# A change to a kernel

A Trainium2 kernel in Tile for eight cores. Each change is traced through the code before it is run; then its result is given, and at the end why.

## The inputs

From the reference program:

~~~python
D_MODEL = 1024
BATCH = 1
SEQ = 128
DEPTH = 1
DEC_BATCH = 1
DEC_SEQ = 1024
PAST_LEN = 128
GRID_W = 64
CHUNK = 128
D_G = 1024
G_HEADS = 8
G_DIM = D_G // G_HEADS
D_RNN = 1024
LRU_HEADS = 16
LRU_DIM = D_RNN // LRU_HEADS
CONV_W = 4
CONV_PAD_L = 2
LRU_C = 8.0
D_FF = 4 * D_MODEL
N_MOD = 6
EPS = 1e-6
SPLITS = [D_G, 2 * D_G, 2 * D_G + D_RNN, 2 * D_G + 2 * D_RNN, 2 * D_G + 2 * D_RNN + D_MODEL]
IN_COLS = 2 * D_G + 2 * D_RNN + 2 * D_MODEL
kernel_name = "hybrid_gmlp_rglru_diffusion_step"
_drawn_inputs = setup_float32
def setup_float32(seed: int = 0) -> dict:
    key = jax.random.key(0)
    ks = jax.random.split(key, 32)
    nrm = lambda k, s, sc: jax.random.normal(k, s, jnp.float32) * sc
    p_lam = jax.random.uniform(ks[20], (DEPTH, 2, D_RNN), jnp.float32, 0.9, 0.999)
    return {
        'x_prompt': nrm(ks[0], (BATCH, SEQ, D_MODEL), 1.0),
        'x_sample': nrm(ks[1], (DEC_BATCH, DEC_SEQ, D_MODEL), 1.0),
        'state_lru': nrm(ks[2], (DEC_BATCH, DEPTH, 2, D_RNN), 0.5),
        'c': nrm(ks[3], (DEC_BATCH, D_MODEL), 1.0),
        'c_ctx': nrm(ks[4], (D_MODEL,), 1.0),
        'w_ada': nrm(ks[5], (DEPTH, D_MODEL, N_MOD * D_MODEL), 0.5 * D_MODEL ** -0.5),
        'b_ada': nrm(ks[6], (DEPTH, N_MOD * D_MODEL), 0.01),
        'g_pre_mix': 1.0 + nrm(ks[7], (DEPTH, D_MODEL), 0.05),
        'g_post_mix': 1.0 + nrm(ks[8], (DEPTH, D_MODEL), 0.05),
        'g_pre_mlp': 1.0 + nrm(ks[9], (DEPTH, D_MODEL), 0.05),
        'g_post_mlp': 1.0 + nrm(ks[10], (DEPTH, D_MODEL), 0.05),
        'w_in': nrm(ks[11], (DEPTH, D_MODEL, IN_COLS), D_MODEL ** -0.5),
        'g_sgu': 1.0 + nrm(ks[12], (DEPTH, D_G), 0.05),
        'w_sp': nrm(ks[13], (DEPTH, G_HEADS, CHUNK, CHUNK), CHUNK ** -0.5),
        'b_sp': 1.0 + nrm(ks[14], (DEPTH, G_HEADS, CHUNK), 0.05),
        'conv_w': nrm(ks[15], (DEPTH, CONV_W, D_RNN), CONV_W ** -0.5),
        'conv_b': nrm(ks[16], (DEPTH, D_RNN), 0.01),
        'w_ra': nrm(ks[17], (DEPTH, 2, LRU_HEADS, LRU_DIM, LRU_DIM), LRU_DIM ** -0.5),
        'b_ra': nrm(ks[18], (DEPTH, 2, D_RNN), 0.1),
        'w_ri': nrm(ks[19], (DEPTH, 2, LRU_HEADS, LRU_DIM, LRU_DIM), LRU_DIM ** -0.5),
        'b_ri': nrm(ks[21], (DEPTH, 2, D_RNN), 0.1),
        'lam': jnp.log(p_lam) - jnp.log1p(-p_lam),
        'w_br_g': nrm(ks[22], (DEPTH, D_G, D_MODEL), D_G ** -0.5),
        'w_br_r': nrm(ks[23], (DEPTH, D_RNN, D_MODEL), D_RNN ** -0.5),
        'w_out': nrm(ks[24], (DEPTH, D_MODEL, D_MODEL), D_MODEL ** -0.5),
        'w_ff1': nrm(ks[25], (DEPTH, D_MODEL, D_FF), D_MODEL ** -0.5),
        'w_ff2': nrm(ks[26], (DEPTH, D_FF, D_MODEL), D_FF ** -0.5),
    }
def setup_float32(seed=0):
    import zlib
    import numpy as np
    out = dict(_drawn_inputs(seed))
    spreads = {}
    factors = {'state_lru': 7.429,
     'g_post_mix': 4.33,
     'g_pre_mlp': 3.628,
     'g_post_mlp': 4.108,
     'g_sgu': 7.947,
     'b_sp': 8.0,
     'b_ra': 2.868}
    for name, (base, spread) in spreads.items():
        noise = np.random.default_rng([zlib.crc32(name.encode()), seed]).standard_normal(out[name].shape)
        drawn = base * np.exp(spread * noise) if base else spread * noise
        out[name] = __import__('jax').numpy.asarray(drawn.astype(out[name].dtype))
    for name, factor in factors.items():
        out[name] = (out[name] * factor).astype(out[name].dtype)
    return out
def setup_inputs():
    return {k: jnp.asarray(v).astype(jnp.bfloat16) for k, v in setup_float32(0).items()}
~~~

## The kernel

This version passes the check below.

~~~python
from contextlib import ExitStack
from concourse import mybir, bass
from concourse.libnrt import PhysicalAddress, get_dma_mask_from_physical, logical_to_physical_core_id
from concourse.masks import make_identity
BF = mybir.dt.bfloat16
F32 = mybir.dt.float32
AF = mybir.ActivationFunctionType
OP = mybir.AluOpType
ET = mybir.EngineType
AX = ("core_a", "core_b", "hbm")
EPS = 1e-6
def input_shard_spec():
    return {
        "c": (None, AX),
        "c_ctx": (AX,),
        "w_ada": (None, AX, None),
        "state_lru": (None, None, None, AX),
        "g_sgu": (None, AX),
        "w_sp": (None, AX, None, None),
        "b_sp": (None, AX, None),
        "conv_w": (None, None, AX),
        "conv_b": (None, AX),
        "w_ra": (None, None, AX, None, None),
        "b_ra": (None, None, AX),
        "w_ri": (None, None, AX, None, None),
        "b_ri": (None, None, AX),
        "lam": (None, None, AX),
        "w_ff1": (None, None, "hbm"),
        "w_ff2": (None, "hbm", None),
    }
def kernel(tc, ins, outs):
    nc = tc.nc
    P = 128
    NO = 144
    NH = (64, 80)
    HL = ((0, 64), (64, 144))
    FL = ((0, 88), (88, 144))
    pid = nc.partition_id()
    SYNC = mybir.DependencyInfo(mybir.DependencyClass.Sync, mybir.DependencyReason.DATA)
    xp, xsamp = ins["x_prompt"][0], ins["x_sample"][0]
    out_p, out_s, out_st = outs[0][0], outs[1][0], outs[2][0, 0]
    with ExitStack() as es:
        cst = es.enter_context(tc.sbuf_pool(name="cst", bufs=1))
        big = es.enter_context(tc.sbuf_pool(name="big", bufs=1))
        ps = es.enter_context(tc.psum_pool(name="ps", bufs=1))
        def zbank(dt=F32, name="zb"):
            return ps.tile([P, 512 if dt == F32 else 1024], dt, name=name, tag="z", bufs=6)
        def sbank(shape, dt=F32, name="sbk"):
            return ps.tile(shape, dt, name=name, tag="s", bufs=2)
        sx_all = cst.tile([P, 8, 2], F32, name="sx_all")
        ss_all = cst.tile([P, 8, 9], F32, name="ss_all")
        ag_all = cst.tile([P, 8, 2, NO], BF, name="ag_all")
        yg_all = cst.tile([P, 8, NO], BF, name="yg_all")
        yr_all = cst.tile([P, 8, NO], BF, name="yr_all")
        h2p = [cst.tile([P, 8, n], BF, name=f"h2p{i}") for i, n in enumerate(NH)]
        fr = [cst.tile([P, 8, hi - lo], BF, name=f"fr{i}") for i, (lo, hi) in enumerate(FL)]
        st_all = cst.tile([2, 8, P], BF, name="st_all")
        tok_all = cst.tile([P, 8, 1], F32, name="tok_all")
        wbr2 = [big.tile([P, 8, 1024], BF, name=f"wb{i}") for i in range(2)]
        wbg, wbr = wbr2
        mod1_all = wbr[:, :, 0:64].bitcast(F32)
        mod2_all = wbr[:, :, 64:192].bitcast(F32)
        cc = es.enter_context(tc.collective(
            replica_groups=[list(range(8))], sems=16,
            shared_outs=[t[:] for t in (sx_all, ss_all, ag_all, yg_all, yr_all, *h2p, *fr, st_all, tok_all,
                                        *wbr2)]))
        sems = list(cc.sems)
        es.enter_context(tc.manual_schedule(engines={ET.PE, ET.Activation, ET.DVE, ET.Pool, ET.SP}))
        def allgather(dst, src, sem, pat="R p f -> S p R f"):
            inc = cc.remote_dma_broadcast_einops(dst[:], src[:], remote_sem=sem, repeat=pat)
            cc.wait_inc(sem, inc, acquire=[dst[:]])
        def alltoall(dst, src, sem, pat="R p S f -> S p R f"):
            inc = cc.remote_dma_broadcast_einops(dst[:], src[:], remote_sem=sem, rearrange=pat)
            cc.wait_inc(sem, inc, acquire=[dst[:]])
        def arms():
            for arm in tc.SwitchCoreId([ET.Pool], n=128):
                me = arm.logical % 8
                def target(r):
                    pd = logical_to_physical_core_id(arm.logical - me + r, arm.node_id_4 & 1, trn_type="TRN2")
                    pa = PhysicalAddress.from_phys(pd)
                    return dict(pid=pa.pnc, routing_id=pa.rid, dma_engine_mask=get_dma_mask_from_physical(arm.pa.phys, pd))
                yield me, target
        def to_partner(dst, src, sem):
            for me, target in arms():
                cc.remote_dma(dst[:], src, remote_sem=sem, **target(me ^ 1))
            cc.wait_inc(sem, 16, acquire=[dst[:]])
        chain = []
        def bigload(out, in_, depth=3, after=None):
            d = nc.sync.dma_start(out=out, in_=in_)
            if len(chain) >= depth:
                tc.add_manual_dep(d.ins, chain[-depth].ins.name, SYNC, reason="load depth")
            if after is not None:
                tc.add_manual_dep(d.ins, after.ins.name, SYNC, reason="leave the queues to the exchange")
            chain.append(d)
        U, V, XR, GR, GA, GB = range(6)
        rvc = cst.tile([4, P], BF, name="rvc")
        rvb = cst.tile([56, P], BF, name="rvb")
        rv2 = cst.tile([11, P], BF, name="rv2")
        rv3 = cst.tile([24, P], BF, name="rv3", tag="rvb")
        nc.sync.dma_start(out=rvc[0:1, :], in_=ins["c"][:, :])
        nc.scalar.dma_start(out=rvc[1:2, :], in_=ins["c_ctx"][:].rearrange("(k p) -> k p", p=P))
        nc.scalar.dma_start(out=rvc[2:4, :], in_=ins["lam"][0])
        wada = ins["w_ada"][0]
        ada1 = [big.tile([P, 1024], BF, name=f"ada1{m}", tag=f"w{6 + m}") for m in range(2)]
        for m in range(2):
            nc.sync.dma_start(out=ada1[m][:], in_=wada[:, 1024 * m:1024 * m + 1024])
        nc.scalar.dma_start(out=rvb[0:48, :], in_=ins["b_ada"][0].rearrange("(k p) -> k p", p=P))
        nc.scalar.dma_start(out=rvb[48:56, :], in_=ins["g_pre_mix"][0].rearrange("(k p) -> k p", p=P))
        xt = big.tile([P, 9, 1024], BF, name="xt", tag="xt")
        xo_row = big.tile([P, 1024], BF, name="xo_row", tag="th2")
        nc.sync.dma_start(out=xo_row[:], in_=xsamp[bass.ds(pid * 128, 128), :])
        XS = xsamp.rearrange("(i p) d -> p i d", p=P)
        wsrc = ins["w_in"][0].rearrange("(k p) n -> p k n", p=P)
        win = [big.tile([P, 8, P], BF, name=f"win{m}", tag=f"w{m}") for m in range(6)]
        def load_w(m):
            bigload(win[m][:], wsrc[:, :, bass.ds(pid * 128 + m * 1024, 128)])
        for i in range(6):
            bigload(xt[:, i], XS[:, i])
        load_w(XR)
        for i in range(6, 8):
            bigload(xt[:, i], XS[:, i])
        bigload(xt[:, 8], xp)
        load_w(V)
        xo_rowp = big.tile([16, 1024], BF, name="xo_rowp", tag="th3")
        bigload(xo_rowp[:], xp[bass.ds(pid * 16, 16), :])
        load_w(GA)
        ada2 = big.tile([P, 4096], BF, name="ada2", tag="ada2")
        load_w(U)
        for h in range(2):
            bigload(ada2[:, 2048 * h:2048 * h + 2048], wada[:, 2048 + 2048 * h:4096 + 2048 * h])
        load_w(GB)
        load_w(GR)
        for j, nm in enumerate(("g_post_mix", "g_pre_mlp", "g_post_mlp")):
            nc.sync.dma_start(out=rv3[8 * j:8 * j + 8, :], in_=ins[nm][0].rearrange("(k p) -> k p", p=P))
        def load_br(t, nm):
            src = ins[nm][0].rearrange("(k p) n -> p k n", p=P)
            for h in range(4):
                bigload(t[:, 2 * h:2 * h + 2], src[:, 2 * h:2 * h + 2])
        load_br(wbg, "w_br_g")
        wout = [big.tile([P, 1024], BF, name=f"wout{k}", tag=f"w{k}") for k in (6, 7)]
        ident = cst.tile([P, P], BF, name="ident")
        make_identity(nc, ident[:])
        ones = cst.tile([P, P], BF, name="ones")
        nc.vector.memset(ones[:], 1.0)
        mhalf = cst.tile([P, 16], F32, name="mhalf")
        nc.vector.memset(mhalf[:], -0.5)
        epst = cst.tile([P, 1], F32, name="epst")
        nc.vector.memset(epst[:], EPS)
        wblk = cst.tile([P, 4, P], BF, name="wblk")
        nc.vector.memset(wblk[:], 0.0)
        rowt = cst.tile([P, 256], BF, name="rowt")
        nc.vector.memset(rowt[:], 0.0)
        xrb = big.tile([P, 1158], BF, name="xrb", tag="xrb")
        nc.vector.memset(xrb[:, 0:2], 0.0)
        nc.vector.memset(xrb[:, 1026:1029], 0.0)
        nc.vector.memset(xrb[:, 1157:1158], 0.0)
        nc.gpsimd.dma_start(out=rv2[0:4, :], in_=ins["conv_w"][0])
        nc.gpsimd.dma_start(out=rv2[4:5, :], in_=ins["conv_b"][:, :])
        nc.gpsimd.dma_start(out=rv2[5:7, :], in_=ins["b_ra"][0])
        nc.gpsimd.dma_start(out=rv2[7:9, :], in_=ins["b_ri"][0])
        nc.gpsimd.dma_start(out=rv2[9:11, :], in_=ins["state_lru"][0, 0])
        warm = cst.tile([P, 1], F32, name="warm")
        tpc = sbank([P, 4], BF, "tpc")
        nc.tensor.transpose(tpc[:], rvc[:], ident[0:4, 0:4])
        v4 = cst.tile([P, 4], F32, name="v4")
        nc.vector.tensor_copy(v4[:], tpc[:])
        thc = cst.tile([P, 2], F32, name="thc")
        nc.scalar.activation(thc[:], v4[:, 0:2], AF.Tanh, scale=0.5)
        lam = v4[:, 2:4]
        sp = cst.tile([P, 8], F32, name="sp")
        nc.vector.tensor_scalar(sp[:, 0:2], lam, -1.0, None, OP.mult)
        tch = cst.tile([P, 2], F32, name="tch")
        nc.vector.scalar_tensor_tensor(tch[:], thc[:], 1.0, v4[:, 0:2], OP.add, OP.mult)
        nc.vector.tensor_tensor(sp[:, 2:4], lam, sp[:, 0:2], OP.min)
        scT = cst.tile([P, 2], BF, name="scT")
        nc.vector.tensor_scalar(scT[:], tch[:], 0.5, None, OP.mult)
        nc.scalar.activation(sp[:, 4:6], sp[:, 2:4], AF.Exp)
        nc.scalar.activation(sp[:, 6:8], sp[:, 4:6], AF.Ln, bias=1.0)
        tpb = sbank([P, 56], BF, "tpb")
        nc.tensor.transpose(tpb[:], rvb[:], ident[0:56, 0:56])
        v1 = cst.tile([P, 56], F32, name="v1")
        nc.vector.tensor_copy(v1[:], tpb[:])
        cs = cst.tile([P, 2], F32, name="cs")
        ncs = cst.tile([P, 2], F32, name="ncs")
        def modpart(w, n, dst):
            for t in range(n):
                nc.tensor.matmul(dst[:, 2 * t:2 * t + 2], lhsT=w(t), rhs=scT[:], start=True, stop=True, skip_group_check=True)
        pm1 = sbank([P, 32], name="pm1")
        modpart(lambda t: ada1[t // 8][:, 128 * (t % 8):128 * (t % 8) + 128], 16, pm1)
        m1p = cst.tile([P, 32], F32, name="m1p", tag="mp")
        nc.vector.tensor_copy(m1p[:], pm1[:])
        allgather(mod1_all, m1p, sems[0])
        ssx = cst.tile([P, 3], F32, name="ssx")
        rsx = cst.tile([P, 9], F32, name="rsx")
        junk = big.tile([P, 2, 1024], BF, name="junk", tag="L5")
        nc.scalar.activation(junk[:, 0, 0:512], xo_row[:, 0:512], AF.Square, accum_out=ssx[:, 0:1])
        nc.vector.scalar_tensor_tensor(junk[:, 1, 0:512], xo_row[:, 512:1024], 1.0, xo_row[:, 512:1024], OP.mult, OP.mult, accum_out=ssx[:, 1:2])
        allgather(sx_all, ssx[:, 0:2], sems[1])
        nc.scalar.activation(warm[:], epst[:], AF.Sqrt)
        for gi, nm in enumerate(("w_ra", "w_ri")):
            for h in range(2):
                nc.gpsimd.dma_start(out=wblk[64 * h:64 * h + 64, 2 * gi:2 * gi + 2, 64 * h:64 * h + 64],
                                    in_=ins[nm][0, :, h].rearrange("d i j -> i d j"))
        wsp = cst.tile([P, P], BF, name="wsp", tag="wsp")
        nc.gpsimd.dma_start(out=wsp[:], in_=ins["w_sp"][0, 0])
        nc.gpsimd.dma_start(out=rowt[0:1, 0:128], in_=ins["b_sp"][0])
        nc.gpsimd.dma_start(out=rowt[0:1, 128:256], in_=ins["g_sgu"][:, :])
        xo = big.tile([P, 8, NO], BF, name="xo")
        tpo = zbank(BF)
        tpo_v = tpo[:].rearrange("p (k t) -> p k t", k=8)
        for k in range(8):
            nc.tensor.transpose(tpo_v[:, k], xo_row[:, 128 * k:128 * k + 128], ident[:])
        wps = sbank([P, P], name="wps")
        for _ in range(44):
            nc.tensor.matmul(wps[:], lhsT=ident[:], rhs=ones[:], start=True, stop=True)
        nc.vector.scalar_tensor_tensor(cs[:], sp[:, 0:2], 0.0, sp[:, 6:8], OP.max, OP.add)
        nc.vector.tensor_scalar(ncs[:], cs[:], -4.0, None, OP.mult)
        nc.vector.tensor_scalar(cs[:], cs[:], 4.0, None, OP.mult)
        tpv2 = sbank([P, 11], BF, "tpv2")
        nc.tensor.transpose(tpv2[:], rv2[:], ident[0:11, 0:11])
        v2 = cst.tile([P, 35], F32, name="v2")
        nc.vector.tensor_copy(v2[:, 24:35], tpv2[:])
        convw, convb = v2[:, 24:28], v2[:, 28:29]
        dg = cst.tile([P, 4, P], BF, name="dg")
        for k in range(4):
            nc.vector.tensor_scalar(dg[:, k], ident[:], convw[:, k:k + 1], None, OP.mult)
        hb = cst.tile([P, 4], F32, name="hb")
        nc.vector.tensor_scalar(hb[:], v2[:, 29:33], 0.5, None, OP.mult)
        nc.vector.tensor_copy(xo[:, :, 0:128], tpo_v)
        hS = big.tile([P, 8, 1152], BF, name="hS", tag="hS")
        xs = [big.tile([P, 2, 1024], BF, name=f"xs{j}", tag=f"L{j}") for j in range(5)]
        def xst(i):
            return xs[i // 2][:, i % 2]
        def scale_x(i, act=False):
            if act:
                nc.scalar.activation(xst(i), xt[:, i], AF.Copy, scale=rsx[:, i:i + 1])
            else:
                nc.vector.tensor_scalar(xst(i), xt[:, i], rsx[:, i:i + 1], None, OP.mult)
        A1 = cst.tile([P, 8, 2], F32, name="A1")
        m1 = cst.tile([P, 16, 2], F32, name="m1", tag="ms")
        def evict(k, lo, hi, c, src):
            if k in (2, 5, 7) and c == 0:
                nc.scalar.activation(hS[:, k, lo:hi], src, AF.Identity, scale=A1[:, k, c:c + 1], bias=m1[:, k, c:c + 1])
            else:
                nc.vector.tensor_scalar(hS[:, k, lo:hi], src, A1[:, k, c:c + 1], m1[:, k, c:c + 1], OP.mult, OP.add)
        def modsum(dst, src, o):
            nc.vector.tensor_reduce(dst.rearrange("p n c -> p (n c)"), src.rearrange("p r n -> p n r"), mybir.AxisListType.X, OP.add)
            nc.vector.tensor_tensor(dst, dst, v1[:, o:o + dst.shape[1]].unsqueeze(2).broadcast_to(list(dst.shape)), OP.add)
        nc.vector.tensor_tensor(rsx[:, 0:8], sx_all[:, :, 0], sx_all[:, :, 1], OP.add)
        nc.scalar.activation(rsx[:, 0:8], rsx[:, 0:8], AF.Sqrt, scale=1.0 / 1024, bias=epst[:])
        nc.vector.reciprocal(rsx[:, 0:8], rsx[:, 0:8])
        scale_x(0)
        scale_x(2, True)
        scale_x(1)
        scale_x(3)
        modsum(m1[:], mod1_all, 0)
        nc.vector.scalar_tensor_tensor(A1[:], m1[:, 8:16], 1.0, v1[:, 48:56].unsqueeze(2).broadcast_to([P, 8, 2]), OP.add, OP.mult)
        def tr_bank(i0, j):
            tp = zbank(BF)
            tpv = tp[:].rearrange("p (k t) -> p k t", k=2)
            for k in range(2):
                for i in range(4):
                    nc.tensor.transpose(tpv[:, k, 128 * i:128 * i + 128], xst(i0 + i)[:, 128 * (2 * j + k):128 * (2 * j + k) + 128], ident[:])
            return tpv
        tps0 = [tr_bank(0, j) for j in range(4)]
        for k in range(8):
            evict(k, 0, 512, 0, tps0[k // 2][:, k % 2])
            if k in (2, 5):
                scale_x((4, 5)[k == 5], True)
        scale_x(6)
        scale_x(7)
        nc.scalar.activation(junk[:, 0], xt[:, 8], AF.Square, accum_out=ssx[:, 2:3])
        nc.scalar.activation(rsx[:, 8:9], ssx[:, 2:3], AF.Sqrt, scale=1.0 / 1024, bias=epst[:])
        PIECES = ((0, 512), (512, 1024), (1024, 1152))
        def zpiece(m, lo, hi):
            zp = zbank()
            for k in range(8):
                nc.tensor.matmul(zp[:, 0:hi - lo], lhsT=win[m][:, k, :], rhs=hS[:, k, lo:hi], start=(k == 0), stop=(k == 7))
            return zp
        W = 1155
        xr_ps = {}
        def xr_mm(j):
            xr_ps[j] = zpiece(XR, *PIECES[j])
        def xr_ev(j):
            lo, hi = PIECES[j]
            off = 2 + lo if lo < 1024 else 1029
            nc.scalar.copy(xrb[:, off:off + hi - lo], xr_ps[j][:, 0:hi - lo])
        gv = big.tile([P, 9, P], BF, name="gv", tag="gv")
        gsq = big.tile([P, 9, P], BF, name="gsq", tag="gsq")
        ssv = cst.tile([P, 9], F32, name="ssv")
        v_ps = {}
        def v_mm(c0, c1):
            zp = zbank()
            for c in range(c0, c1):
                for k in range(8):
                    nc.tensor.matmul(zp[:, 128 * (c - c0):128 * (c - c0) + 128], lhsT=hS[:, k, 128 * c:128 * c + 128],
                                     rhs=win[V][:, k, :], start=(k == 0), stop=(k == 7))
            v_ps[c0] = zp
        def v_ev(c0, c1):
            nc.scalar.activation(gv[:, c0:c1], v_ps[c0][:, 0:128 * (c1 - c0)].rearrange("p (c f) -> p c f", f=P), AF.Gelu_apprx_tanh)
        xr_mm(0)
        xr_ev(0)
        for j in range(4):
            tpv = tr_bank(4, j)
            for k in range(2):
                evict(2 * j + k, 512, 1024, 0, tpv[:, k])
        nc.scalar.activation(warm[:], epst[:], AF.Gelu_apprx_tanh)
        nc.vector.reciprocal(rsx[:, 8:9], rsx[:, 8:9])
        scale_x(8)
        xr_mm(1)
        xr_ev(1)
        tpp = zbank(BF)
        tppv = tpp[:].rearrange("p (k t) -> p k t", k=8)
        for k in range(8):
            nc.tensor.transpose(tppv[:, k], xst(8)[:, 128 * k:128 * k + 128], ident[:])
        for k in (1, 3, 5, 7):
            nc.scalar.activation(hS[:, k, 1024:1152], tppv[:, k], AF.Identity, scale=A1[:, k, 1:2], bias=m1[:, k, 1:2])
        xc = big.tile([P, W], BF, name="xc", tag="xc")
        GP = ((0, 512), (512, 1024), (1024, W))
        def conv(j):
            lo, hi = GP[j]
            zp = zbank()
            for k in range(4):
                nc.tensor.matmul(zp[:, 0:hi - lo], lhsT=dg[:, k], rhs=xrb[:, lo + k:hi + k], start=(k == 0), stop=(k == 3))
            nc.vector.tensor_scalar(xc[:, lo:hi], zp[:, 0:hi - lo], convb, None, OP.add)
        th = [big.tile([P, W], F32, name=f"th{g}", tag=f"L{2 + g}") for g in range(2)]
        th += [big.tile([P, W], BF, name=f"th{g}", tag=f"th{g}") for g in (2, 3)]
        def gate(g, j):
            lo, hi = GP[j]
            gp = zbank()
            nc.tensor.matmul(gp[:, 0:hi - lo], lhsT=wblk[:, g, :], rhs=xc[:, lo:hi], start=True, stop=True)
            nc.scalar.activation(th[g][:, lo:hi], gp[:, 0:hi - lo], AF.Tanh, bias=hb[:, g:g + 1], scale=0.5)
        conv(0)
        conv(1)
        for k in (0, 2, 4, 6):
            evict(k, 1024, 1152, 1, tppv[:, k])
        for j in range(2):
            for g in range(2):
                gate(g, j)
        v_mm(0, 4)
        xr_mm(2)
        xr_ev(2)
        v_ev(0, 4)
        conv(2)
        v_mm(8, 9)
        v_ev(8, 9)
        for g in range(2):
            gate(g, 2)
        v_mm(4, 8)
        v_ev(4, 8)
        tpo2 = sbank([P, 8, 16], BF, "tpo2")
        for k in range(8):
            nc.tensor.transpose(tpo2[:, k], xo_rowp[:, 128 * k:128 * k + 128], ident[0:16, 0:16])
        nc.vector.tensor_copy(xo[:, :, 128:144], tpo2[:])
        tpw = sbank([P, P], BF, "tpw")
        nc.tensor.transpose(tpw[:], wsp[:], ident[:])
        wspT = cst.tile([P, P], BF, name="wspT")
        nc.vector.tensor_copy(wspT[:], tpw[:])
        gps = sbank([P, P], name="gps")
        nc.tensor.matmul(gps[:], lhsT=ones[:], rhs=rowt[:, 128:256], start=True, stop=True)
        gbc = cst.tile([P, P], BF, name="gbc", tag="wsp")
        nc.vector.tensor_copy(gbc[:], gps[:])
        for g in (2, 3):
            for j in range(3):
                gate(g, j)
        pm2 = sbank([P, 64], name="pm2")
        modpart(lambda t: ada2[:, 128 * t:128 * t + 128], 32, pm2)
        m2p = cst.tile([P, 64], F32, name="m2p", tag="mp")
        nc.vector.tensor_tensor(gsq[:], gv[:], gv[:], OP.mult)
        nc.vector.tensor_reduce(ssv[:], gsq[:], mybir.AxisListType.X, OP.add)
        allgather(ss_all, ssv, sems[2])
        vn = big.tile([P, 9, P], BF, name="vn", tag="vn")
        nc.gpsimd.tensor_tensor(vn[:], gv[:], gbc[:].unsqueeze(1).broadcast_to([P, 9, P]), OP.mult)
        nc.vector.tensor_copy(m2p[:], pm2[:])
        allgather(mod2_all, m2p, sems[3])
        for d in range(2):
            nc.vector.scalar_tensor_tensor(th[2 + d][:], th[2 + d][:], 1.0, xc[:], OP.add, OP.mult)
        av = [big.tile([P, W], F32, name=f"av{d}", tag=f"L{d}") for d in range(2)]
        ty = [big.tile([P, W], F32, name=f"ty{d}", tag=f"L{4 + d}") for d in range(2)]
        ag = big.tile([P, 8, 2, NO], BF, name="ag", tag="ag")
        yg = big.tile([P, 8, NO], BF, name="yg", tag="yg")
        yr = big.tile([P, 8, NO], BF, name="yr", tag="yr")
        gu = big.tile([P, 1152], BF, name="gu", tag="gu")
        ggr = big.tile([P, 1152], BF, name="ggr", tag="ggr")
        def slots(t, lo, hi):
            return t[:, lo // 128:hi // 128, 0:128] if lo < 1024 else t[:, :, 128:144]
        def pview(ap, lo):
            return ap.rearrange("p (s t) -> p s t", t=128 if lo < 1024 else 16)
        for d in range(2):
            nc.scalar.activation(ty[d][:], th[d][:], AF.Tanh, bias=cs[:, d:d + 1], scale=cs[:, d:d + 1])
            nc.scalar.activation(av[d][:], th[d][:], AF.Exp, bias=ncs[:, d:d + 1], scale=ncs[:, d:d + 1])
        def decay(d):
            nc.vector.scalar_tensor_tensor(ty[d][:], th[d][:], 1.0, ty[d][:], OP.add, OP.mult)
        def raw_z(dst, m, idx):
            lo, hi = PIECES[idx]
            zp = zpiece(m, lo, hi)
            if dst is ag:
                nc.vector.tensor_copy(slots(ag[:, :, 0], lo, hi), pview(zp[:, 0:hi - lo], lo))
            else:
                nc.vector.tensor_copy(dst[:, lo:hi], zp[:, 0:hi - lo])
        for idx in range(3):
            raw_z(ag, GA, idx)
        tpv3 = sbank([P, 24], BF, "tpv3")
        nc.tensor.transpose(tpv3[:], rv3[:], ident[0:24, 0:24])
        nc.vector.tensor_copy(v2[:, 0:24], tpv3[:])
        rv = cst.tile([P, 9], F32, name="rv")
        nc.vector.tensor_reduce(rv[:], ss_all[:].rearrange("p r c -> p c r"), mybir.AxisListType.X, OP.add)
        nc.vector.tensor_scalar(rv[:], rv[:], 1.0 / 1024, EPS, OP.mult, OP.add)
        nc.gpsimd.tensor_tensor(rv[:], rv[:], mhalf[:, 0:9], OP.pow)
        for d in range(2):
            nc.gpsimd.tensor_tensor(th[d][:], av[d][:], av[d][:], OP.mult)
        M2 = cst.tile([P, 32, 2], F32, name="M2", tag="ms")
        modsum(M2[:], mod2_all, 16)
        load_br(wbr, "w_br_r")
        coef = cst.tile([P, 4, 8, 2], F32, name="coef")
        def vecb(o):
            return v2[:, o:o + 8].unsqueeze(2).broadcast_to([P, 8, 2])
        nc.vector.scalar_tensor_tensor(coef[:, 0], M2[:, 0:8], 0.5, vecb(0), OP.mult, OP.mult)
        nc.vector.tensor_copy(coef[:, 1], M2[:, 8:16])
        nc.vector.scalar_tensor_tensor(coef[:, 2], M2[:, 16:24], 1.0, vecb(8), OP.add, OP.mult)
        nc.vector.tensor_tensor(coef[:, 3], M2[:, 24:32], vecb(16), OP.mult)
        raw_z(gu, U, 0)
        decay(0)
        raw_z(gu, U, 1)
        for c in range(9):
            nc.vector.tensor_scalar(vn[:, c], vn[:, c], rv[:, c:c + 1], None, OP.mult)
        raw_z(gu, U, 2)
        decay(1)
        for d in range(2):
            nc.scalar.activation(ty[d][:], ty[d][:], AF.Sqrt, scale=0.25)
        def spatial(idx):
            lo, hi = PIECES[idx]
            c0, c1 = lo // 128, hi // 128
            n = c1 - c0
            zp = zbank()
            nc.tensor.matmul(zp[:, 0:128 * n], lhsT=ones[:], rhs=rowt[:, 0:128].unsqueeze(1).broadcast_to([P, n, P]), start=True, stop=False,
                             skip_group_check=True)
            for c in range(c0, c1):
                nc.tensor.matmul(zp[:, 128 * (c - c0):128 * (c - c0) + 128], lhsT=vn[:, c], rhs=wspT[:], start=False, stop=(c == c1 - 1),
                                 skip_group_check=True)
            return zp
        hv = [big.tile([P, W], BF, name=f"hv{d}", tag=f"L{2 + d}") for d in range(2)]
        def scan(d):
            a, b, h, h0 = av[d], ty[d], hv[d], v2[:, 33 + d:34 + d]
            if d == 0:
                nc.vector.tensor_tensor_scan(h[:, 0:1024], a[:, 0:1024], b[:, 0:1024], h0, OP.mult, OP.add)
                nc.vector.tensor_tensor_scan(h[:, 1027:W], a[:, 1027:W], b[:, 1027:W], 0.0, OP.mult, OP.add)
            else:
                nc.vector.tensor_tensor_scan(h[:, 1023::-1], a[:, 1023::-1], b[:, 1023::-1], h0, OP.mult, OP.add)
                nc.vector.tensor_tensor_scan(h[:, W - 1:1026:-1], a[:, W - 1:1026:-1], b[:, W - 1:1026:-1], 0.0, OP.mult, OP.add)
        def drive(d):
            nc.vector.scalar_tensor_tensor(ty[d][:], ty[d][:], 0.5e-6, th[2 + d][:], OP.max, OP.mult)
        drive(0)
        scan(0)
        nc.scalar.activation(gu[:], gu[:], AF.Gelu_apprx_tanh)
        for idx in range(3):
            lo, hi = PIECES[idx]
            zp = zpiece(GB, lo, hi)
            nc.scalar.activation(slots(ag[:, :, 1], lo, hi), pview(zp[:, 0:hi - lo], lo), AF.Tanh, scale=0.5)
        nc.scalar.activation(ag[:, :, 0], ag[:, :, 0], AF.Tanh, scale=0.5)
        sps = [spatial(idx) for idx in range(3)]
        for idx in range(3):
            lo, hi = PIECES[idx]
            nc.vector.tensor_tensor(slots(yg, lo, hi), pview(gu[:, lo:hi], lo), pview(sps[idx][:, 0:hi - lo], lo), OP.mult)
        drive(1)
        alltoall(yg_all, yg, sems[5])
        alltoall(ag_all, ag, sems[4], "R p S j f -> S p R j f")
        for idx in range(3):
            lo, hi = PIECES[idx]
            zp = zpiece(GR, lo, hi)
            nc.scalar.activation(ggr[:, lo:hi], zp[:, 0:hi - lo], AF.Gelu_apprx_tanh)
        nc.scalar.activation(warm[:], epst[:], AF.Sqrt)
        scan(1)
        st2 = cst.tile([P, 2], BF, name="st2")
        nc.vector.tensor_tensor(hv[0][:, 0:1024], hv[0][:, 0:1024], hv[1][:, 0:1024], OP.add)
        nc.vector.tensor_copy(st2[:, 0:1], hv[0][:, W - 1:W])
        nc.vector.tensor_copy(st2[:, 1:2], hv[1][:, 1027:1028])
        nc.vector.tensor_tensor(hv[0][:, 1027:W], hv[0][:, 1027:W], hv[1][:, 1027:W], OP.add)
        for lo, hi in ((0, 1024), (1024, 1152)):
            o = lo if lo == 0 else 1027
            yr_op = nc.vector.tensor_tensor(slots(yr, lo, hi), pview(hv[0][:, o:o + hi - lo], lo), pview(ggr[:, lo:hi], lo), OP.mult)
        alltoall(yr_all, yr, sems[6])
        worder = (6, 7, XR, V, GA, GB, U, GR)
        wout += [big.tile([P, 1024], BF, name=f"wout{k}", tag=f"w{k}") for k in worder[2:]]
        src = ins["w_out"][0].rearrange("(k p) n -> p k n", p=P)
        ff1 = big.tile([P, 8, 2048], BF, name="ff1")
        ff2 = [big.tile([P, 8, 1024], BF, name=f"ff2{h}", tag=("xt", "hS")[h]) for h in range(2)]
        src1 = ins["w_ff1"][0].rearrange("(k p) n -> p k n", p=P)
        src2 = ins["w_ff2"][0].rearrange("(k p) n -> p k n", p=P)
        for k in range(7):
            bigload(wout[k][:], src[:, k])
        bigload(wout[7][:], src[:, 7], after=yr_op)
        for k in range(8):
            bigload(ff1[:, k], src1[:, k])
        for h in range(8):
            bigload(ff2[h // 4][:, 2 * (h % 4):2 * (h % 4) + 2], src2[:, 2 * h:2 * h + 2])
        cx = [big.tile([P, 8, NO], dt, name=f"cx{q}", tag=tg) for q, (dt, tg) in
              enumerate(((F32, "L4"), (F32, "L5"), (F32, "ag"), (BF, "xc")))]
        for q in (0, 2, 1, 3):
            nc.gpsimd.tensor_copy(cx[q][:, :, 0:128], coef[:, q, :, 0:1].broadcast_to([P, 8, 128]))
            nc.gpsimd.tensor_copy(cx[q][:, :, 128:144], coef[:, q, :, 1:2].broadcast_to([P, 8, 16]))
        def full(dt, name, tag):
            return big.tile([P, 8, NO], dt, name=name, tag=tag)
        TB1, TB2 = full(F32, "tb1", "L0"), full(F32, "tb2", "L1")
        X1, TT = full(F32, "x1", "L2"), full(F32, "t", "L3")
        MGT, SQ = full(BF, "mg", "gu"), full(BF, "sq", "gv")
        H2 = [big.tile([P, 8, n], BF, name=f"h2{i}", tag=("vn", "gsq")[i]) for i, n in enumerate(NH)]
        def stage(lhs, rhs, nk, n, m0, m1):
            zp = zbank()
            for m in range(m0, m1):
                for k in range(nk):
                    nc.tensor.matmul(zp[:, (m - m0) * n:(m - m0 + 1) * n], lhsT=lhs(k, m), rhs=rhs(k), start=(k == 0), stop=(k == nk - 1))
            return zp[:, 0:(m1 - m0) * n].rearrange("p (m t) -> p m t", t=n)
        def cols(w):
            return lambda k, m: w[:, k, 128 * m:128 * m + 128]
        MG = (((0, 8),), ((0, 4), (4, 8)))
        def branch(t, w, src, j, i, g):
            (lo, hi), (m0, m1) = HL[i], MG[i][g]
            zv = stage(cols(w), lambda k: src[:, k, lo:hi], 8, hi - lo, m0, m1)
            nc.vector.scalar_tensor_tensor(t[:, m0:m1, lo:hi], ag_all[:, m0:m1, j, lo:hi], 1.0, zv, OP.add, OP.mult)
        def branch_r(i, g):
            (lo, hi), (m0, m1) = HL[i], MG[i][g]
            branch(TB2, wbr, yr_all, 1, i, g)
            nc.vector.tensor_tensor(MGT[:, m0:m1, lo:hi], TB1[:, m0:m1, lo:hi], TB2[:, m0:m1, lo:hi], OP.add)
        def ssum(lo, hi):
            sps = sbank([P, hi - lo], name="ssps")
            for m in range(8):
                nc.tensor.matmul(sps[:], lhsT=ones[:], rhs=SQ[:, m, lo:hi], start=(m == 0), stop=(m == 7))
            return sps
        def rstd(sps, tag):
            n = sps.shape[1]
            r = cst.tile([P, n], F32, name=f"rst{tag}", tag="rst", bufs=2)
            nc.scalar.activation(r[:], sps[:], AF.Sqrt, scale=1.0 / 1024, bias=epst[:])
            nc.vector.reciprocal(r[:], r[:])
            return r[:].unsqueeze(1).broadcast_to([P, 8, n])
        zo = {}
        def outproj(i, g):
            (lo, hi), (m0, m1) = HL[i], MG[i][g]
            zo[i, g] = stage(lambda k, m: wout[k][:, 128 * m:128 * m + 128], lambda k: MGT[:, worder_k(k), lo:hi], 8, hi - lo, m0, m1)
            nc.scalar.activation(SQ[:, m0:m1, lo:hi], zo[i, g], AF.Square, scale=0.5)
        def out_ev(i, g):
            (lo, hi), (m0, m1) = HL[i], MG[i][g]
            nc.vector.tensor_tensor(TT[:, m0:m1, lo:hi], zo[i, g], cx[0][:, m0:m1, lo:hi], OP.mult)
        def worder_k(k):
            return k
        def mid1(i, sps):
            lo, hi = HL[i]
            r = rstd(sps, f"a{i}")
            nc.vector.tensor_tensor(TT[:, :, lo:hi], TT[:, :, lo:hi], r, OP.mult)
            nc.vector.tensor_tensor(X1[:, :, lo:hi], TT[:, :, lo:hi], xo[:, :, lo:hi], OP.add)
            nc.scalar.activation(SQ[:, :, lo:hi], X1[:, :, lo:hi], AF.Square)
            nc.vector.tensor_tensor(TT[:, :, lo:hi], X1[:, :, lo:hi], cx[2][:, :, lo:hi], OP.mult)
        def mid2(i, sps):
            lo, hi = HL[i]
            r = rstd(sps, f"b{i}")
            nc.vector.tensor_tensor(TT[:, :, lo:hi], TT[:, :, lo:hi], r, OP.mult)
            nc.vector.tensor_tensor(H2[i][:], TT[:, :, lo:hi], cx[1][:, :, lo:hi], OP.add)
            to_partner(h2p[i], H2[i][:], sems[7 + i])
        ft2 = big.tile([P, 2, 16, NO], BF, name="ft2", tag="ada2")
        fto, ftp = ft2[:, 0], ft2[:, 1]
        nrl = [0]
        def ff1_group(ft, src, i, m0, m1):
            lo, hi = HL[i]
            n = hi - lo
            zv = stage(cols(ff1), lambda k: src[:, k], 8, n, m0, m1)
            nrl[0] += 1
            rl = big.tile([P, m1 - m0, n], BF, name=f"rl{n}", tag=("rl", "xrb")[nrl[0] % 2])
            nc.scalar.activation(rl[:], zv, AF.Relu)
            nc.vector.tensor_tensor(ft[:, m0:m1, lo:hi], rl[:], rl[:], OP.mult)
        for i in range(2):
            for g in range(len(MG[i])):
                branch(TB1, wbg, yg_all, 0, i, g)
        branch_r(0, 0)
        branch_r(1, 0)
        outproj(0, 0)
        out_ev(0, 0)
        branch_r(1, 1)
        sA1 = ssum(*HL[0])
        mid1(0, sA1)
        outproj(1, 0)
        outproj(1, 1)
        sA2 = ssum(*HL[0])
        out_ev(1, 0)
        mid2(0, sA2)
        out_ev(1, 1)
        tok = cst.tile([P, 1], F32, name="tok")
        nc.gpsimd.tensor_copy(tok[:], MGT[:, 7, 143:144])
        allgather(tok_all, tok, sems[12])
        sB1 = ssum(*HL[1])
        mid1(1, sB1)
        for m0 in (0, 8):
            ff1_group(fto, H2[0], 0, m0, m0 + 8)
        sB2 = ssum(*HL[1])
        mid2(1, sB2)
        for m0 in (0, 8):
            ff1_group(ftp, h2p[0], 0, m0, m0 + 8)
        for m0 in range(0, 16, 4):
            ff1_group(fto, H2[1], 1, m0, m0 + 4)
        x1b = full(BF, "x1b", "yr")
        nc.gpsimd.tensor_copy(x1b[:], X1[:])
        x1row = big.tile([P, 2, 1024], BF, name="x1row", tag="L1")
        tp = zbank(BF)
        for k in range(8):
            nc.tensor.transpose(tp[0:88, 128 * k:128 * k + 128], x1b[:, k, 0:88], ident[:])
        nc.scalar.copy(x1row[0:88, 0], tp[0:88, :])
        tp = zbank(BF)
        for k in range(8):
            o = 64 * (k // 4)
            nc.tensor.transpose(tp[o:o + 64, 128 * (k % 4):128 * (k % 4) + 128], x1b[:, k, 80:144], ident[:])
        nc.scalar.copy(x1row[:, 1, 0:512], tp[:, 0:512])
        tps = sbank([2, P], BF, name="tps")
        nc.tensor.transpose(tps[:], st2[:], ident[:])
        strow = cst.tile([2, P], BF, name="strow")
        nc.vector.tensor_copy(strow[:], tps[:])
        allgather(st_all, strow, sems[11])
        for m0 in range(0, 16, 4):
            ff1_group(ftp, h2p[1], 1, m0, m0 + 4)
        nc.sync.dma_start(out=out_st.rearrange("s (r p) -> s r p", p=P), in_=st_all[:])
        yrow = [big.tile([88, 1024], BF, name="yrow0", tag="th2"), big.tile([128, 512], BF, name="yrow1", tag="th3")]
        for t in yrow:
            nc.gpsimd.tensor_copy(t[:, 0:8], tok_all[0:t.shape[0], :, 0])
        GB2 = full(BF, "gf", "gu")
        fs = [big.tile([P, 8, hi - lo], BF, name=f"fs{i}", tag=("yg", "vn")[i]) for i, (lo, hi) in enumerate(FL)]
        def ff2_mm(ft, j, m0, m1, extra=None):
            lo, hi = FL[j]
            n = hi - lo
            zp = zbank()
            for m in range(m0, m1):
                o = zp[:, (m - m0) * n:(m - m0 + 1) * n]
                for k in range(16):
                    nc.tensor.matmul(o, lhsT=ff2[k // 8][:, k % 8, 128 * m:128 * m + 128], rhs=ft[:, k, lo:hi],
                                     start=(k == 0), stop=(k == 15 and extra is None))
                if extra is not None:
                    nc.tensor.matmul(o, lhsT=ident[:], rhs=extra[:, m], start=False, stop=True)
            return zp[:, 0:(m1 - m0) * n].rearrange("p (m t) -> p m t", t=n)
        def partner_mm(j, m0, m1):
            nc.scalar.copy(fs[j][:, m0:m1], ff2_mm(ftp, j, m0, m1))
            if m1 == 8:
                to_partner(fr[j], fs[j][:], sems[9 + j])
        def own_mm(j, m0, m1):
            lo, hi = FL[j]
            zv = ff2_mm(fto, j, m0, m1, fr[j])
            nc.scalar.activation(SQ[:, m0:m1, lo:hi], zv, AF.Square)
            nc.vector.tensor_tensor(GB2[:, m0:m1, lo:hi], zv, cx[3][:, m0:m1, lo:hi], OP.mult)
        def own_pe(j, ps2, m0, m1):
            lo, hi = ((0, 88), (80, 144))[j]
            n = hi - lo
            sps, tp = ps2
            for o in ((0,), (0, 64))[j]:
                for m in range(m0, m1):
                    nc.tensor.matmul(sps[o:o + n, :], lhsT=SQ[:, m, lo:hi], rhs=ones[:, 0:1], start=(m == 0), stop=(m == 7),
                                     skip_group_check=True)
            for k in range(m0, m1):
                o, c = (0, k) if j == 0 else (64 * (k // 4), k % 4)
                nc.tensor.transpose(tp[o:o + n, 128 * c:128 * c + 128], GB2[:, k, lo:hi], ident[:])
        def own_rows(j, ps2):
            np_ = (88, 128)[j]
            sps, tp = ps2
            w = (1024, 512)[j]
            r = cst.tile([P, 1], F32, name=f"rr{j}")
            nc.scalar.activation(r[0:np_, :], sps[0:np_, :], AF.Sqrt, scale=1.0 / 1024, bias=epst[0:np_, :])
            nc.vector.reciprocal(r[0:np_, :], r[0:np_, :])
            nc.vector.scalar_tensor_tensor(yrow[j][:], tp[0:np_, 0:w], r[0:np_, :], x1row[0:np_, j, 0:w], OP.mult, OP.add)
            dst = ydst[j]
            for me, target in arms():
                if me:
                    cc.remote_dma(dst[:, me], yrow[j][:], remote_sem=sems[13 + j], **target(0))
                else:
                    inc = sum(target(r)["dma_engine_mask"].bit_count() for r in range(1, 8))
                    cc.wait_inc(sems[13 + j], inc, acquire=[dst])
        ydst = [wbr2[0][0:88], wbr2[1][:, :, 0:512]]
        OS = out_s.rearrange("(r t) d -> t r d", t=128)
        OPR = out_p.rearrange("(r t) d -> t r d", t=16)
        t0 = sbank([P, 1], name="ssr"), None
        partner_mm(0, 0, 4)
        partner_mm(0, 4, 8)
        own_mm(0, 0, 4)
        own_mm(0, 4, 8)
        partner_mm(1, 0, 4)
        t0 = t0[0], zbank(BF)
        own_pe(0, t0, 0, 8)
        partner_mm(1, 4, 8)
        own_rows(0, t0)
        nc.scalar.dma_start(out=OS[0:88, 0], in_=yrow[0][:])
        nc.sync.dma_start(out=OS[0:88, 1:8], in_=ydst[0][:, 1:8])
        t1 = sbank([P, 1], name="ssr1"), zbank(BF)
        own_mm(1, 0, 4)
        own_mm(1, 4, 8)
        own_pe(1, t1, 0, 4)
        own_pe(1, t1, 4, 8)
        own_rows(1, t1)
        for h in range(2):
            c = slice(512 * h, 512 * h + 512)
            (nc.scalar, nc.sync)[h].dma_start(out=OS[88:128, 1:8, c], in_=ydst[1][64 * h + 8:64 * h + 48, 1:8])
            (nc.scalar, nc.sync)[h].dma_start(out=OPR[:, 1:8, c], in_=ydst[1][64 * h + 48:64 * h + 64, 1:8])
            (nc.scalar, nc.sync)[h].dma_start(out=OS[88:128, 0, c], in_=yrow[1][64 * h + 8:64 * h + 48])
            (nc.scalar, nc.sync)[h].dma_start(out=OPR[:, 0, c], in_=yrow[1][64 * h + 48:64 * h + 64])
~~~

## The check

Each version is built for the chip and then run in the instruction-level simulator with its race detector on. The run must end, and the outputs must be finite and agree with the reference within bounds. A version can fail by a data race, a semaphore race, a deadlock, NaN or inf, wrong values, a read of memory that it has not written, or a refusal by the build. The simulator fills memory that was never written with NaN and refuses most reads of bytes that still belong to an earlier tile. Tile gives a tile its slot at its first write; tiles of one tag take their slots in the order in which the code first writes them, while other ready work may be reordered; a deadlock over slots is found when the kernel is built. The race detector takes semaphore waits and drains, with what follows from them, as order. Queue order serves between TensorE's matmuls and transposes, except in the row-tile case below; on another engine it does not order a compute instruction's write after an earlier compute instruction's read, whatever the distance. It also counts as data races, when nothing orders them, two engines on one PSUM bank and 32-partition quadrant, reads included; two matmuls from different row tiles of one tiling mode into one bank and quadrant; and two Pool instructions in which different Q7 cores both read or both write the same 16 partitions, the cores being counted from each operand's start partition. A wait on an engine's compute instruction covers its earlier compute instructions. Most reads of SBUF or PSUM bytes last written under another tensor's name are refused, padding included.

## Change 1, to the kernel above

~~~diff
--- before.py
+++ after.py
@@ -109,6 +109,7 @@
         xt = big.tile([P, 9, 1024], BF, name="xt", tag="xt")
         xo_row = big.tile([P, 1024], BF, name="xo_row", tag="th2")
         nc.sync.dma_start(out=xo_row[:], in_=xsamp[bass.ds(pid * 128, 128), :])
+        nc.sync.dma_start(out=xt[:, 8], in_=xp)
         XS = xsamp.rearrange("(i p) d -> p i d", p=P)
         wsrc = ins["w_in"][0].rearrange("(k p) n -> p k n", p=P)
         win = [big.tile([P, 8, P], BF, name=f"win{m}", tag=f"w{m}") for m in range(6)]
@@ -119,7 +120,6 @@
         load_w(XR)
         for i in range(6, 8):
             bigload(xt[:, i], XS[:, i])
-        bigload(xt[:, 8], xp)
         load_w(V)
         xo_rowp = big.tile([16, 1024], BF, name="xo_rowp", tag="th3")
         bigload(xo_rowp[:], xp[bass.ds(pid * 16, 16), :])
@@ -196,6 +196,8 @@
         nc.scalar.activation(junk[:, 0, 0:512], xo_row[:, 0:512], AF.Square, accum_out=ssx[:, 0:1])
         nc.vector.scalar_tensor_tensor(junk[:, 1, 0:512], xo_row[:, 512:1024], 1.0, xo_row[:, 512:1024], OP.mult, OP.mult, accum_out=ssx[:, 1:2])
         allgather(sx_all, ssx[:, 0:2], sems[1])
+        nc.vector.scalar_tensor_tensor(junk[:, 1], xt[:, 8], 1.0, xt[:, 8], OP.mult, OP.mult, accum_out=ssx[:, 2:3])
+        nc.vector.tensor_copy(rsx[:, 8:9], ssx[:, 2:3])
         nc.scalar.activation(warm[:], epst[:], AF.Sqrt)
         for gi, nm in enumerate(("w_ra", "w_ri")):
             for h in range(2):
@@ -210,22 +212,17 @@
         tpo_v = tpo[:].rearrange("p (k t) -> p k t", k=8)
         for k in range(8):
             nc.tensor.transpose(tpo_v[:, k], xo_row[:, 128 * k:128 * k + 128], ident[:])
-        wps = sbank([P, P], name="wps")
-        for _ in range(44):
-            nc.tensor.matmul(wps[:], lhsT=ident[:], rhs=ones[:], start=True, stop=True)
         nc.vector.scalar_tensor_tensor(cs[:], sp[:, 0:2], 0.0, sp[:, 6:8], OP.max, OP.add)
         nc.vector.tensor_scalar(ncs[:], cs[:], -4.0, None, OP.mult)
         nc.vector.tensor_scalar(cs[:], cs[:], 4.0, None, OP.mult)
         tpv2 = sbank([P, 11], BF, "tpv2")
         nc.tensor.transpose(tpv2[:], rv2[:], ident[0:11, 0:11])
+        wps = sbank([P, P], name="wps")
+        for _ in range(44):
+            nc.tensor.matmul(wps[:], lhsT=ident[:], rhs=ones[:], start=True, stop=True)
         v2 = cst.tile([P, 35], F32, name="v2")
         nc.vector.tensor_copy(v2[:, 24:35], tpv2[:])
         convw, convb = v2[:, 24:28], v2[:, 28:29]
-        dg = cst.tile([P, 4, P], BF, name="dg")
-        for k in range(4):
-            nc.vector.tensor_scalar(dg[:, k], ident[:], convw[:, k:k + 1], None, OP.mult)
-        hb = cst.tile([P, 4], F32, name="hb")
-        nc.vector.tensor_scalar(hb[:], v2[:, 29:33], 0.5, None, OP.mult)
         nc.vector.tensor_copy(xo[:, :, 0:128], tpo_v)
         hS = big.tile([P, 8, 1152], BF, name="hS", tag="hS")
         xs = [big.tile([P, 2, 1024], BF, name=f"xs{j}", tag=f"L{j}") for j in range(5)]
@@ -247,10 +244,11 @@
             nc.vector.tensor_reduce(dst.rearrange("p n c -> p (n c)"), src.rearrange("p r n -> p n r"), mybir.AxisListType.X, OP.add)
             nc.vector.tensor_tensor(dst, dst, v1[:, o:o + dst.shape[1]].unsqueeze(2).broadcast_to(list(dst.shape)), OP.add)
         nc.vector.tensor_tensor(rsx[:, 0:8], sx_all[:, :, 0], sx_all[:, :, 1], OP.add)
-        nc.scalar.activation(rsx[:, 0:8], rsx[:, 0:8], AF.Sqrt, scale=1.0 / 1024, bias=epst[:])
-        nc.vector.reciprocal(rsx[:, 0:8], rsx[:, 0:8])
+        nc.scalar.activation(rsx[:], rsx[:], AF.Sqrt, scale=1.0 / 1024, bias=epst[:])
+        nc.vector.reciprocal(rsx[:], rsx[:])
         scale_x(0)
         scale_x(2, True)
+        scale_x(8, True)
         scale_x(1)
         scale_x(3)
         modsum(m1[:], mod1_all, 0)
@@ -263,14 +261,26 @@
                     nc.tensor.transpose(tpv[:, k, 128 * i:128 * i + 128], xst(i0 + i)[:, 128 * (2 * j + k):128 * (2 * j + k) + 128], ident[:])
             return tpv
         tps0 = [tr_bank(0, j) for j in range(4)]
+        tpp = zbank(BF)
+        tppv = tpp[:].rearrange("p (k t) -> p k t", k=8)
+        for k in range(8):
+            nc.tensor.transpose(tppv[:, k], xst(8)[:, 128 * k:128 * k + 128], ident[:])
         for k in range(8):
             evict(k, 0, 512, 0, tps0[k // 2][:, k % 2])
-            if k in (2, 5):
-                scale_x((4, 5)[k == 5], True)
+        nc.gpsimd.tensor_scalar(xst(4), xt[:, 4], rsx[:, 4:5], None, OP.mult)
+        scale_x(5, True)
         scale_x(6)
         scale_x(7)
-        nc.scalar.activation(junk[:, 0], xt[:, 8], AF.Square, accum_out=ssx[:, 2:3])
-        nc.scalar.activation(rsx[:, 8:9], ssx[:, 2:3], AF.Sqrt, scale=1.0 / 1024, bias=epst[:])
+        for k in range(8):
+            if k % 2:
+                nc.scalar.activation(hS[:, k, 1024:1152], tppv[:, k], AF.Identity, scale=A1[:, k, 1:2], bias=m1[:, k, 1:2])
+            else:
+                evict(k, 1024, 1152, 1, tppv[:, k])
+        dg = cst.tile([P, 4, P], BF, name="dg")
+        for k in range(4):
+            nc.vector.tensor_scalar(dg[:, k], ident[:], convw[:, k:k + 1], None, OP.mult)
+        hb = cst.tile([P, 4], F32, name="hb")
+        nc.vector.tensor_scalar(hb[:], v2[:, 29:33], 0.5, None, OP.mult)
         PIECES = ((0, 512), (512, 1024), (1024, 1152))
         def zpiece(m, lo, hi):
             zp = zbank()
@@ -304,17 +314,11 @@
             tpv = tr_bank(4, j)
             for k in range(2):
                 evict(2 * j + k, 512, 1024, 0, tpv[:, k])
+        xr_mm(2)
+        xr_ev(2)
+        xr_mm(1)
         nc.scalar.activation(warm[:], epst[:], AF.Gelu_apprx_tanh)
-        nc.vector.reciprocal(rsx[:, 8:9], rsx[:, 8:9])
-        scale_x(8)
-        xr_mm(1)
         xr_ev(1)
-        tpp = zbank(BF)
-        tppv = tpp[:].rearrange("p (k t) -> p k t", k=8)
-        for k in range(8):
-            nc.tensor.transpose(tppv[:, k], xst(8)[:, 128 * k:128 * k + 128], ident[:])
-        for k in (1, 3, 5, 7):
-            nc.scalar.activation(hS[:, k, 1024:1152], tppv[:, k], AF.Identity, scale=A1[:, k, 1:2], bias=m1[:, k, 1:2])
         xc = big.tile([P, W], BF, name="xc", tag="xc")
         GP = ((0, 512), (512, 1024), (1024, W))
         def conv(j):
@@ -330,28 +334,24 @@
             gp = zbank()
             nc.tensor.matmul(gp[:, 0:hi - lo], lhsT=wblk[:, g, :], rhs=xc[:, lo:hi], start=True, stop=True)
             nc.scalar.activation(th[g][:, lo:hi], gp[:, 0:hi - lo], AF.Tanh, bias=hb[:, g:g + 1], scale=0.5)
-        conv(0)
-        conv(1)
-        for k in (0, 2, 4, 6):
-            evict(k, 1024, 1152, 1, tppv[:, k])
-        for j in range(2):
-            for g in range(2):
-                gate(g, j)
-        v_mm(0, 4)
-        xr_mm(2)
-        xr_ev(2)
-        v_ev(0, 4)
-        conv(2)
+        for j in range(3):
+            conv(j)
+        tpo2 = sbank([P, 8, 16], BF, "tpo2")
+        for k in range(8):
+            nc.tensor.transpose(tpo2[:, k], xo_rowp[:, 128 * k:128 * k + 128], ident[0:16, 0:16])
+        nc.vector.tensor_copy(xo[:, :, 128:144], tpo2[:])
         v_mm(8, 9)
         v_ev(8, 9)
-        for g in range(2):
-            gate(g, 2)
+        for g in range(4):
+            gate(g, 0)
+        v_mm(0, 4)
+        v_ev(0, 4)
+        for g in range(4):
+            gate(g, 1)
         v_mm(4, 8)
         v_ev(4, 8)
-        tpo2 = sbank([P, 8, 16], BF, "tpo2")
-        for k in range(8):
-            nc.tensor.transpose(tpo2[:, k], xo_rowp[:, 128 * k:128 * k + 128], ident[0:16, 0:16])
-        nc.vector.tensor_copy(xo[:, :, 128:144], tpo2[:])
+        for g in range(4):
+            gate(g, 2)
         tpw = sbank([P, P], BF, "tpw")
         nc.tensor.transpose(tpw[:], wsp[:], ident[:])
         wspT = cst.tile([P, P], BF, name="wspT")
@@ -360,9 +360,6 @@
         nc.tensor.matmul(gps[:], lhsT=ones[:], rhs=rowt[:, 128:256], start=True, stop=True)
         gbc = cst.tile([P, P], BF, name="gbc", tag="wsp")
         nc.vector.tensor_copy(gbc[:], gps[:])
-        for g in (2, 3):
-            for j in range(3):
-                gate(g, j)
         pm2 = sbank([P, 64], name="pm2")
         modpart(lambda t: ada2[:, 128 * t:128 * t + 128], 32, pm2)
         m2p = cst.tile([P, 64], F32, name="m2p", tag="mp")
@@ -390,6 +387,7 @@
             nc.scalar.activation(ty[d][:], th[d][:], AF.Tanh, bias=cs[:, d:d + 1], scale=cs[:, d:d + 1])
             nc.scalar.activation(av[d][:], th[d][:], AF.Exp, bias=ncs[:, d:d + 1], scale=ncs[:, d:d + 1])
         def decay(d):
+            nc.vector.tensor_tensor(th[d][:], av[d][:], av[d][:], OP.mult)
             nc.vector.scalar_tensor_tensor(ty[d][:], th[d][:], 1.0, ty[d][:], OP.add, OP.mult)
         def raw_z(dst, m, idx):
             lo, hi = PIECES[idx]
@@ -407,8 +405,6 @@
         nc.vector.tensor_reduce(rv[:], ss_all[:].rearrange("p r c -> p c r"), mybir.AxisListType.X, OP.add)
         nc.vector.tensor_scalar(rv[:], rv[:], 1.0 / 1024, EPS, OP.mult, OP.add)
         nc.gpsimd.tensor_tensor(rv[:], rv[:], mhalf[:, 0:9], OP.pow)
-        for d in range(2):
-            nc.gpsimd.tensor_tensor(th[d][:], av[d][:], av[d][:], OP.mult)
         M2 = cst.tile([P, 32, 2], F32, name="M2", tag="ms")
         modsum(M2[:], mod2_all, 16)
         load_br(wbr, "w_br_r")
@@ -422,10 +418,10 @@
         raw_z(gu, U, 0)
         decay(0)
         raw_z(gu, U, 1)
+        decay(1)
+        raw_z(gu, U, 2)
         for c in range(9):
             nc.vector.tensor_scalar(vn[:, c], vn[:, c], rv[:, c:c + 1], None, OP.mult)
-        raw_z(gu, U, 2)
-        decay(1)
         for d in range(2):
             nc.scalar.activation(ty[d][:], ty[d][:], AF.Sqrt, scale=0.25)
         def spatial(idx):
~~~

### Trace

1. The hunks in the diff's order.
- The load of `xt[:, 8]` becomes a plain `nc.sync.dma_start`, ahead of the chain. The `bigload` of it goes, so the chain is one entry shorter.
- The prompt sum of squares goes to DVE: `junk[:, 1]` (tag L5), `ssx[:, 2:3]`, then a copy to `rsx[:, 8:9]`.
- `tpv2` is now written before the 44 `wps` matmuls (PSUM tag "s", 2 slots). `dg` and `hb` move down.
- Sqrt and reciprocal cover `rsx[:]`, 9 columns. `scale_x(8, True)` comes early.
- `tpp` (tag "z", 6 slots) is filled right after `tps0`. `xst(4)` (L2) is scaled on Pool. The prompt evictions of `hS[:, k, 1024:1152]` move up, with `dg` and `hb` after them.
- `xr_mm(2)` and `xr_ev(2)` run before `xr_mm(1)`; the late prompt block goes.
- `conv`, `tpo2`, `v_mm` and `gate` are reordered. The separate loop for gates 2 and 3 goes.
- `th[d] = av[d]*av[d]` moves from Pool into `decay`, on DVE. `decay(1)` comes before `raw_z(gu, U, 2)`, and the `vn` scaling after it.

2. Load. `xt`, `xp` and `nc.sync` all exist before the new line. The destination is [128,1024] and so is `xp`. `chain` is only indexed as `chain[-depth]`, so a missing entry shifts which earlier load is waited on, and every dependency still points backwards. The readers of `xt[:, 8]` are the DVE square and `scale_x(8, True)`, both traced after the write. Tag "xt" later goes to `ff2[0]`, long after the last read.

3. Prompt statistic. Is column 8 of `rsx` complete before the 9-column Sqrt? The DVE instruction squares all 1024 columns with `accum_out=ssx[:, 2:3]`, and `tensor_copy` writes `rsx[:, 8:9]`. Then DVE adds `sx_all` into columns 0:8, so all 9 columns are written before `AF.Sqrt` over `rsx[:]`. The scale of 1/1024 suits a full-row sum.

The Trainium skill's VectorE page warns that DVE program order does not make a same-engine read-after-write safe, least of all for a [P,1] statistic. Here the accumulator write and the copy are both accesses of tile `ssx`, so Tile draws the wait. `junk[:, 1]` overwrites the first square's output on DVE, also tracked. `allgather` reads `ssx[:, 0:2]` while column 2 is written: different bytes. `junk[:, 0, 512:1024]` is now never written, but nothing reads it.

Does DVE wait here on something that waits on DVE? It waits only on a local load, and the `m1p` copy precedes it. No cycle.

4. Tag "s". First writes run `tpc`, `tpb`, `pm1`, `tpv2`, `wps`, `tpo2`, `tpw`. `tpv2` takes the slot of `tpb`, freed by the `v1` copy. `wps` takes that of `pm1`, freed by the `m1p` copy. `tpo2` and `tpw` need those of `tpv2` and `wps`: the `v2` copy is on DVE well before, and `wps` has no reader. `tpv2` needs `rv2`, whose five Pool DMAs are issued before any exchange. Every release lies earlier in program order.

5. Moved `dg` and `hb`. `conv` reads `dg` and `gate` reads `hb` only when called, and both calls come after the new place. `convw` views `v2[:, 24:28]`, which is already copied. This closes at once.

6. Tag "z". The first six are `tpo` and four of `tps0`, then `tpp`: exactly 6 slots. The seventh, `xr_mm(0)`, needs `tpo`'s slot, and `nc.vector.tensor_copy(xo[:, :, 0:128], tpo_v)` stands on DVE before the `rsx` sums. `tr_bank(4, j)` for j = 0..3 takes the four `tps0` banks, freed by the evictions of k = 0..7. `xr_mm(2)` takes `tpp`'s, freed by the eight prompt evictions. `xr_mm(1)` takes the one freed by `xr_ev(0)`. Could PE wait on an eviction that waits on later PE work? The ACT and DVE evictions of `tps0` and `tpp` depend on transposes already issued, and on `A1` and `m1`, computed before. No cycle.

7. Bank sharing. The new loop alternates readers of `tppv`: odd k on ACT, even k on DVE (`evict` with c=1 goes to DVE). All lie in one 2 KiB bank. The PSUM page of the Trainium skill says even two reads on one bank and quadrant from different engines collide. Is anything ordering them? Both are accesses of the same tile `tpp`, and Tile serializes any same-bank pair of two engines within a tensor, so DVE k=0, ACT k=1, DVE k=2 and so on get waits. Each wait points to the preceding k, so the ping-pong ends at k=7.

8. Pool `xst(4)`. `nc.gpsimd.tensor_scalar(xst(4), xt[:, 4], rsx[:, 4:5], None, OP.mult)` has SBUF operands only, with no PSUM, and a [P,1] fp32 scalar. Multiplication is an ordinary elementwise operation. All operands start at partition 0, so each Q7 core stays on its own 16 partitions. The Trainium skill does not list `tensor_scalar` expressly for GpSimd; this leaves a small legality risk. ACT writes the other half, `xst(5)`: disjoint bytes. Pool's wait is on the reciprocal, which waits on `sx_all`, whose sends are earlier on Pool. The reader `tr_bank(4, j)` follows.

9. `xst(8)` is `xs[4][:, 0]`, tag L4, written by ACT before the `tpp` transposes. `ty[0]` takes L4 later, after those reads.

10. Convolution inputs. `xr_ev(0)` writes `xrb` 2:514, `xr_ev(1)` 514:1026, `xr_ev(2)` 1029:1157; the memsets give 0:2, 1026:1029 and 1157. `conv(0)` reads to 515, `conv(1)` to 1027, `conv(2)` 1024:1158. All three evictions now precede all three convolutions, and `hS[:, k, 1024:1152]` has all eight k before `xr_mm(2)` and `v_mm(8, 9)`.

11. Gates. `th[2]` and `th[3]` take tags th2 and th3, held by `xo_row` and `xo_rowp`. `gate(3, 0)` now comes early: is `xo_rowp` still to be read then? The `tpo2` transposes were moved ahead of `v_mm(8, 9)` and thus of every gate, so its last read comes first. `xo_row` was read by `tpo` and the squares. `th[0]` and `th[1]` need L2 and L3, whose last readers are `tr_bank(4, j)`. The calls cover g = 0..3 for j = 0, 1, 2, all twelve, so `th` is full. `xo_rowp`'s load depends only on chain predecessors.

12. `decay`. `th[d]` is read by ACT's Tanh and Exp, then overwritten on DVE by `av[d]*av[d]`. Tile draws that write-after-read, and the next DVE instruction reads `th[d]` with a tracked dependency. The value matches the old one: `(av² + 1) * ty`. `hv` takes L2 and L3 afterwards. No use of the Pool product remains.

13. The `vn` scaling needs `rv` from Pool's pow and `vn` from Pool, both earlier. `spatial` reads `vn` afterwards. `raw_z(gu, U, 2)` before it only shifts DVE work.

14. No exchange semaphore, count or shared buffer changes, and tile sizes are equal. The riskiest new access is the alternating ACT and DVE reads of `tpp`, closed by the per-tensor bank ordering of step 7. Next is the early `gate(3, 0)` on tag th3, closed by the moved `tpo2` transposes. The forecast is that it passes, with a residue for the Pool instruction.

Verdict before the run: it passes the check (chance of passing: 88 in 100).

### Result

The version passed the check.

## Why change 1 passed

A near version deadlocked:

~~~text
concourse.bass_interp.DeadlockException: Deadlock detected!
Tile th3_500 (needed by I-540, InstActivation from kernel.py::336) is waiting for a slot of tag 'th3' (without tag= or offset=, a tile's tag is its name) of pool 'big' (bufs=1); all of that tag's slots are held by xo_rowp_161.
Tile zb_587 (needed by I-588, InstMatmult from kernel.py::306) is waiting for a slot of tag 'z' of pool 'ps' (bufs=6); all of that tag's slots are held by zb_538, zb_541, zb_575, zb_578, zb_581, zb_584.
If the tiles on a line above must be live at the same time, raise bufs= for their tag or give some of them another tag.
[cut]
~~~

From that version to this one:

~~~diff
--- before.py
+++ after.py
@@ -337,4 +337,8 @@
         for j in range(3):
             conv(j)
+        tpo2 = sbank([P, 8, 16], BF, "tpo2")
+        for k in range(8):
+            nc.tensor.transpose(tpo2[:, k], xo_rowp[:, 128 * k:128 * k + 128], ident[0:16, 0:16])
+        nc.vector.tensor_copy(xo[:, :, 128:144], tpo2[:])
         v_mm(8, 9)
         v_ev(8, 9)
@@ -349,8 +353,4 @@
         for g in range(4):
             gate(g, 2)
-        tpo2 = sbank([P, 8, 16], BF, "tpo2")
-        for k in range(8):
-            nc.tensor.transpose(tpo2[:, k], xo_rowp[:, 128 * k:128 * k + 128], ident[0:16, 0:16])
-        nc.vector.tensor_copy(xo[:, :, 128:144], tpo2[:])
         tpw = sbank([P, P], BF, "tpw")
         nc.tensor.transpose(tpw[:], wsp[:], ident[:])
~~~

The place most easily broken is tag `th3`, with one slot. `xo_rowp` holds it until its last readers, the eight `tpo2` transposes, have run; `th[3]` needs it at its first write, the Tanh of `gate(3, 0)`. The change pulls the gates of g = 3 forward: the first gate block is now `for g in range(4): gate(g, 0)`. What keeps it right is that the `tpo2` block was moved too, ahead of `v_mm(8, 9)` and every gate.

The near version left that block after `gate(g, 2)`. Its message says so: `th3_500`, needed by the activation I-540, waits for the slot held by `xo_rowp_161`. The transposes that would release it stood later on the tensor queue, behind matmuls needing "z" banks. All six of those were held, `zb_538` and `zb_541` among them, likely the banks of `gate(3, 0)` and the following `v_mm(0, 4)`. ACT was stuck at I-540 and so could not evict the later banks, and the matmul I-588 could get none. PE never reached the transposes.

The rule, from the message and the manual schedule in the code: the last read of a one-slot tile must be reachable without the first write of its successor. In the kernel before the change, the gates of g = 2 and 3 came in a loop after the `tpo2` block.

On a chip. No chip run of this version is shown, and a pass in the simulator leaves that open.

The trace in hindsight. The forecast was right. Step 11 decided it: it asked whether `xo_rowp` was still to be read when `gate(3, 0)` comes, and closed it with the moved `tpo2` transposes, the very move the near version lacked. Step 4 recounts as true: with two slots the order `tpc`, `tpb`, `pm1`, `tpv2`, `wps` puts `tpv2` on `tpb`'s slot and `wps` on `pm1`'s. The result settles step 8's doubt, that Pool `tensor_scalar` builds and runs in the simulator, and step 7's, that the alternating readers of `tppv` raise no race there.

To carry over. When manually scheduled work that first writes a tile of a one-slot tag is moved earlier, check that every last read of the tag's previous tile, here the transposes of `xo_rowp`, still comes first on its own engine and does not sit behind work that needs the new tile.
